# A change to a kernel

A Trainium2 kernel in raw Bass. Each change is traced through the code before it is run; then its result is given, and at the end why.

## The inputs

From the reference program:

~~~python
D_MODEL = 1024
BATCH = 1
SEQ = 1024
DEPTH = 1
SSM_WIDTH = 512
SSM_GROUP = 16
SSM_GROUPS = SSM_WIDTH // SSM_GROUP
SSM_STATE = 64
STEP_MIN = 0.001
STEP_MAX = 0.1
RET_HEADS = 4
RET_DK = 128
RET_DV = 256
RET_QK_WIDTH = RET_HEADS * RET_DK
RET_V_WIDTH = RET_HEADS * RET_DV
RET_CHUNK = 128
ROPE_BASE = 10000.0
D_FF = 4 * D_MODEL
EPS = 1e-6
IN_WIDTH = SSM_WIDTH + 2 * RET_QK_WIDTH + 2 * RET_V_WIDTH + 2 * D_MODEL
IN_SPLITS = (
    SSM_WIDTH,
    SSM_WIDTH + RET_QK_WIDTH,
    SSM_WIDTH + 2 * RET_QK_WIDTH,
    SSM_WIDTH + 2 * RET_QK_WIDTH + RET_V_WIDTH,
    SSM_WIDTH + 2 * RET_QK_WIDTH + 2 * RET_V_WIDTH,
    SSM_WIDTH + 2 * RET_QK_WIDTH + 2 * RET_V_WIDTH + D_MODEL,
)
kernel_name = "hybrid_s5_retention_gated_trunk"
_drawn_inputs = setup_inputs
def setup_inputs(seed: int = 0) -> dict:
    key = jax.random.key(seed)
    ks = jax.random.split(key, 24)
    f32 = jnp.float32
    nrm = lambda k, shape, scale: jax.random.normal(k, shape, f32) * scale
    G, P, C = SSM_GROUPS, SSM_STATE, SSM_GROUP
    x = jax.random.normal(ks[0], (BATCH, SEQ, D_MODEL), f32)
    w_in = nrm(ks[1], (DEPTH, D_MODEL, IN_WIDTH), D_MODEL ** -0.5)
    lam_re = -0.5 + nrm(ks[2], (DEPTH, G, P), 0.01)
    lam_im = math.pi * jnp.broadcast_to(jnp.arange(P, dtype=f32), (DEPTH, G, P)) + nrm(ks[3], (DEPTH, G, P), 0.01)
    b_re = nrm(ks[4], (DEPTH, G, P, C), (2.0 * C) ** -0.5)
    b_im = nrm(ks[5], (DEPTH, G, P, C), (2.0 * C) ** -0.5)
    c_re = nrm(ks[6], (DEPTH, G, C, P), (2.0 * P) ** -0.5)
    c_im = nrm(ks[7], (DEPTH, G, C, P), (2.0 * P) ** -0.5)
    d_skip = nrm(ks[8], (DEPTH, SSM_WIDTH), 1.0)
    log_step = jax.random.uniform(ks[9], (DEPTH, G), f32, math.log(STEP_MIN), math.log(STEP_MAX))
    w_glu = nrm(ks[10], (DEPTH, SSM_WIDTH, SSM_WIDTH), SSM_WIDTH ** -0.5)
    b_glu = nrm(ks[11], (DEPTH, SSM_WIDTH), 0.01)
    w_proj_ssm = nrm(ks[12], (DEPTH, SSM_WIDTH, D_MODEL), SSM_WIDTH ** -0.5)
    w_proj_ret = nrm(ks[13], (DEPTH, RET_V_WIDTH, D_MODEL), RET_V_WIDTH ** -0.5)
    w_out = nrm(ks[14], (DEPTH, D_MODEL, D_MODEL), D_MODEL ** -0.5)
    norm_mix = 1.0 + nrm(ks[15], (DEPTH, D_MODEL), 0.02)
    norm_mlp = 1.0 + nrm(ks[16], (DEPTH, D_MODEL), 0.02)
    w_up = nrm(ks[17], (DEPTH, D_MODEL, D_FF), D_MODEL ** -0.5)
    w_down = nrm(ks[18], (DEPTH, D_FF, D_MODEL), D_FF ** -0.5)
    norm_final = 1.0 + nrm(ks[19], (D_MODEL,), 0.02)
    return {"x": x, "w_in": w_in, "lam_re": lam_re, "lam_im": lam_im,
            "b_re": b_re, "b_im": b_im, "c_re": c_re, "c_im": c_im,
            "d_skip": d_skip, "log_step": log_step, "w_glu": w_glu, "b_glu": b_glu,
            "w_proj_ssm": w_proj_ssm, "w_proj_ret": w_proj_ret, "w_out": w_out,
            "norm_mix": norm_mix, "norm_mlp": norm_mlp, "w_up": w_up, "w_down": w_down,
            "norm_final": norm_final}
def setup_inputs(seed=0):
    import zlib
    import numpy as np
    out = dict(_drawn_inputs(seed))
    spreads = {}
    factors = {'lam_re': 64.0,
     'lam_im': 37.744,
     'b_re': 52.496,
     'b_im': 53.168,
     'c_re': 53.048,
     'c_im': 53.04,
     'log_step': 38.336,
     'b_glu': 45.957,
     'norm_mix': 3.938,
     'norm_mlp': 3.286,
     'norm_final': 8.182}
    for name, (base, spread) in spreads.items():
        noise = np.random.default_rng([zlib.crc32(name.encode()), seed]).standard_normal(out[name].shape)
        drawn = base * np.exp(spread * noise) if base else spread * noise
        out[name] = __import__('jax').numpy.asarray(drawn.astype(out[name].dtype))
    for name, factor in factors.items():
        out[name] = (out[name] * factor).astype(out[name].dtype)
    return out
~~~

## The kernel

This version passes the check below. Parts that the changes do not touch are left out, as marked.

~~~python
from contextlib import ExitStack
import concourse.bass as bass
from concourse import mybir
F32 = mybir.dt.float32
F32R = mybir.dt.float32r
BF16 = mybir.dt.bfloat16
I32 = mybir.dt.int32
ALU = mybir.AluOpType
ACT = mybir.ActivationFunctionType
P = 128
SEQ = 1024
D = 1024
KT = D // P
NCH = SEQ // P
HALF = 512
FF = 4096
FB = 512
N_FB = FF // FB
SSM = 512
GROUPS, STATE, CH = 32, 64, 16
T = P // CH
NT = SEQ // T
MT = SSM // P
PAIRS = GROUPS // 2
QP = PAIRS // MT
GB = 2 * QP
HEADS, DK, DV = 4, 128, 256
EPS = 1e-6
GA = MT + 2
COL_Q = SSM
COL_K = COL_Q + HEADS * DK
COL_V = COL_K + HEADS * DK
COL_G = COL_V + HEADS * DV
COL_GATE = COL_G + HEADS * DV
LD_U, LD_GATE, LD_GLU, LD_PA, LD_RET, LD_PB, LD_OUT, LD_MLP = 0, 4, 20, 22, 26, 50, 58, 66
GR_U, GR_GATE, GR_GLU, GR_PA, GR_RET, GR_PB, GR_OUT, GR_MLP = 0, 1, 5, 6, 8, 16, 18, 20
OUT_U, OUT_GATE, OUT_GLU, OUT_PA, OUT_RET, OUT_PB, OUT_OUT, OUT_MLP = 0, 8, 40, 48, 64, 128, 144, 160
SP_Z, SP_Y, SP_YA, SP_YB, SP_M, SP_Z2, SP_HID = 0, 16, 20, 28, 36, 52, 68
STEPS_FIRST, STEPS_MID, STEPS_LAST = (2, 3, 7), (1, 2, 5), (0, 1, 4)
LN2 = (0.693359375, -2.12194440e-4)
MAGIC = 12582912.0
# ... lines 42 to 53 left out
PER_BATCH = 13
PER_HEAD = 10 * NCH
class Chain:
    def __init__(self, eng, sem):
        self.eng, self.sem, self.n, self.off, self.mark = eng, sem, 0, 0, 0
    def link(self, ins):
        self.n += 1
        ins.then_inc(self.sem, 1)
        self.eng.wait_ge(self.sem, self.off + self.n)
    def enter(self, i, per):
        self.off, self.mark, self.per = i * per, self.n, per
    def leave(self, trips):
        assert self.n - self.mark == self.per, (self.n - self.mark, self.per)
        self.n += (trips - 1) * self.per
        self.off = 0
def build(nc, t):
    with ExitStack() as ctx:
        def sb(name, shape, dt=F32, where=ctx):
            return where.enter_context(nc.sbuf_tensor(name, shape, dt))
        def sem(name):
            return ctx.enter_context(nc.semaphore(name))
# ... lines 75 to 77 left out
        stage = sb("stage", [P, 2, 2 * HALF])
        w_hi = sb("w_hi", [P, 2, KT, HALF], F32R)
        w_lo = sb("w_lo", [P, 2, KT, HALF], F32R)
# ... lines 81 to 83 left out
        with ExitStack() as r:
            h_res = sb("h_res", [P, NCH, D], F32, r)
            hid_hi = sb("hid_hi", [P, FB // P, SEQ], F32R, r)
            with ExitStack() as q:
                hid_lo = sb("hid_lo", [P, FB // P, SEQ], F32R, q)
# ... lines 89 to 91 left out
        ctx.enter_context(nc.sbuf_tensor("region1", [P, 2 * KT * SEQ], F32))
# ... lines 93 to 167 left out
        with ExitStack() as r:
            m_hi = sb("m_hi", [P, KT, SEQ], F32R, r)
            m_lo = sb("m_lo", [P, KT, SEQ], F32R, r)
            ss2 = sb("ss2", [P, NCH], F32, r)
            rs2 = sb("rs2", [P, NCH], F32, r)
# ... lines 173 to 175 left out
            with ExitStack() as q:
                h_junk = sb("h_junk", [P, D], BF16, q)
                relu = sb("relu", [P, 2, HALF], F32, q)
        acc = ctx.enter_context(nc.psum_tensor("acc", [P, 4, HALF], F32))
        aux = ctx.enter_context(nc.psum_tensor("aux", [P, 4, HALF], F32))
        u_dram = nc.dram_tensor("u_dram", (MT, P, T, NT), F32, kind="Internal").ap()
        y_dram = nc.dram_tensor("y_dram", (MT, P, T, NT), F32, kind="Internal").ap()
        gate_dram = nc.dram_tensor("gate_dram", (2 * KT, P, SEQ), F32, kind="Internal").ap()
        ma_dram = nc.dram_tensor("ma_dram", (KT, P, SEQ), F32, kind="Internal").ap()
# ... lines 185 to 192 left out
        raw = [sem(f"raw{i}") for i in range(2)]
        raw_qkv = [sem(f"raw_qkv{i}") for i in range(2)]
        hi_pool = sem("hi_pool")
        w_ready = sem("w_ready")
        out_ready = sem("out_ready")
        out_free = sem("out_free")
        hi_done = sem("hi_done")
        hi_part = sem("hi_part")
        lo_done = sem("lo_done")
        chain_v = sem("chain_v")
        tick_pool = sem("tick_pool")
# ... lines 204 to 249 left out
        z2_turned = sem("z2_turned")
        squared = sem("squared")
        nf_in = sem("nf_in")
        f_ss = sem("f_ss")
        f_done = sem("f_done")
        f_rstd = sem("f_rstd")
        f_scaled = sem("f_scaled")
        f_done_pool = sem("f_done_pool")
        stored = sem("stored")
        nf = stage[:, 0, :]
        block = ctx.enter_context(nc.Block())
        @block.sync
        def _(sp):
            def load(n, src, k=2, waits=None):
                s = n % 2 if waits is None else waits[1]
                if waits is not None:
                    sp.wait_ge(w_ready, waits[0])
                elif n >= 2:
                    sp.wait_ge(w_ready, n - 1)
                sp.dma_start(stage[:, s, :].rearrange("p (k c) -> p k c", k=k), src).then_inc(raw[s], 16)
# ... lines 270 to 331 left out
            with sp.Fori(0, N_FB) as f:
                for i in range(4):
                    n = LD_MLP + i
                    load(n, w_up[:, 2 * i:2 * i + 2, bass.ds(f * FB, FB)], waits=(f * 8 + (n - 1), n % 2))
                for i in range(4):
                    n = LD_MLP + 4 + i
                    load(n, w_dn[:, bass.ds(f * (FB // P) + i, 1), :], k=1, waits=(f * 8 + (n - 1), n % 2))
            sp.wait_ge(w_ready, LD_MLP + 8 * N_FB)
            nfin = t["norm_final"]
            sp.dma_start(nf, bass.AP(tensor=nfin.tensor, offset=0, ap=[[0, P], [1, D]])).then_inc(nf_in, 16)
            for c in range(NCH):
                if c % 2 == 0 or c == NCH - 1:
                    sp.wait_ge(f_done, (c + 1) // 2 + 1)
                else:
                    sp.wait_ge(f_done_pool, c // 2 + 1)
                sp.dma_start(out_rows[:, c, :], h_res[:, c, :]).then_inc(stored, 16)
            sp.wait_ge(stored, 16 * NCH)
        @block.gpsimd
        def _(pool):
            def split(ready, count, s, slot, u0, n_done, freed=None, quiet=None):
                if freed is not None:
                    pool.wait_ge(out_ready, freed)
                pool.wait_ge(ready, count)
                if not isinstance(n_done, int):
                    pool.sem_inc(tick_pool, 1)
# ... lines 357 to 371 left out
            def regular(n, gr, i, seen, freed, quiet=None):
                split(raw[n % 2], 16 * (seen + 1), n % 2, gr % 2, 2 * i, n + 1, freed=freed if i == 0 else None,
                      quiet=quiet)
# ... lines 375 to 398 left out
            for i in range(4):
                n = LD_PB + i
                cast(raw[n % 2], 16 * (g_slot + i // 2 + 1), n % 2, GR_PB % 2, 2 * i, freed=OUT_PB - 8 if i == 0 else None)
            pool.wait_ge(lo_done, SP_YB + KT)
            for base, gr in ((LD_PB, GR_PB), (LD_OUT, GR_OUT)):
                for j in range(1 if base == LD_PB else 0, 2):
# ... lines 405 to 407 left out
            with pool.Fori(0, N_FB) as f:
                for b in range(2):
                    for i in range(4):
                        n = LD_MLP + 4 * b + i
                        split(raw[n % 2], f * 64 + 16 * (g_slot + (n - LD_PB) // 2 + 1), n % 2, (GR_MLP + b) % 2,
                              2 * i, f * 8 + (n + 1), freed=f * 24 + (OUT_MLP - 8 + 8 * b) if i == 0 else None)
            pool.wait_ge(nf_in, 16)
            for p, c in enumerate((1, 3, 5)):
                pool.wait_ge(f_scaled, p + 1)
                nc.gpsimd.tensor_tensor(h_res[:, c, :], h_res[:, c, :], nf, ALU.mult).then_inc(f_done_pool, 1)
        @block.tensor
        def _(pe):
            def three(out, s_hi, s_lo, m_hi_, m_lo_, first, last):
                nc.tensor.matmul(out, s_hi, m_hi_, start=first, stop=False)
                nc.tensor.matmul(out, s_hi, m_lo_, start=False, stop=False)
                return nc.tensor.matmul(out, s_lo, m_hi_, start=False, stop=last)
            def wait_bank(n):
                pe.wait_ge(out_free, n - 3)
# ... lines 426 to 679 left out
            def turn_z2(c):
                pe.wait_ge(z2_scaled, c + 1)
                for b in range(2):
                    n = 2 * c + b
                    if n >= 4:
                        pe.wait_ge(lo_done, SP_Z2 + n - 3)
                    for q in range(4):
                        k = 4 * b + q
                        mm = nc.tensor.transpose(aux[:, n % 4, q * P:(q + 1) * P], zb[:, c % 2, k * P:(k + 1) * P],
                                                 ident[:])
                    mm.then_inc(z2_turned, 1)
            for j in range(2):
                for c in range(NCH):
# ... lines 693 to 695 left out
                    for k in range(KT):
                        if n == OUT_OUT:
                            pe.wait_ge(lo_done, SP_M + 2 * k + 2)
                        if c == 0 and k % 2 == 0:
                            pe.wait_ge(w_ready, LD_OUT + 4 * j + k // 2 + 1)
                        mm = three(acc[:, n % 4, :], m_hi[:, k, c * P:(c + 1) * P], m_lo[:, k, c * P:(c + 1) * P],
                                   w_hi[:, slot, k, :], w_lo[:, slot, k, :], k == 0, k == KT - 1)
                    mm.then_inc(out_ready, 1)
                    if j == 1 and c >= 2:
                        turn_z2(c - 2)
            def mlp_block(f, first):
                pe.wait_ge(lo_done, SP_Z2 + 8)
                for half in range(2):
                    for q in range(FB // P):
                        n = OUT_MLP + 4 * half + q
                        slot = GR_MLP % 2
                        if first and n in (OUT_MLP + 1, OUT_MLP + 2):
                            turn_z2(NCH - 3 + n - OUT_MLP)
                        if half == 1 and q == 0:
                            pe.wait_ge(lo_done, SP_Z2 + 16)
                        pe.wait_ge(out_free, f * 24 + (n - 3))
                        for k in range(KT):
                            if half == 0 and q == 0 and k % 2 == 0:
                                pe.wait_ge(w_ready, f * 8 + (LD_MLP + k // 2 + 1))
                            mm = three(acc[:, n % 4, :], w_hi[:, slot, k, q * P:(q + 1) * P],
                                       w_lo[:, slot, k, q * P:(q + 1) * P], m_hi[:, k, half * HALF:(half + 1) * HALF],
                                       m_lo[:, k, half * HALF:(half + 1) * HALF], k == 0, k == KT - 1)
                        mm.then_inc(out_ready, 1)
                for j in range(2):
                    for c in range(NCH):
                        n = OUT_MLP + 8 + 8 * j + c
                        slot = (GR_MLP + 1) % 2
                        pe.wait_ge(out_free, f * 24 + (n - 3))
                        if j == 0 and c % 4 == 0:
                            pe.wait_ge(lo_done, f * 8 + (SP_HID + c + 4))
                        for q in range(FB // P):
                            if j == 0 and c == 0:
                                pe.wait_ge(w_ready, f * 8 + (LD_MLP + 4 + q + 1))
                            mm = three(acc[:, n % 4, :], hid_hi[:, q, c * P:(c + 1) * P],
                                       hid_lo[:, q, c * P:(c + 1) * P], w_hi[:, slot, 2 * q + j, :],
                                       w_lo[:, slot, 2 * q + j, :], q == 0, q == FB // P - 1)
                        mm.then_inc(out_ready, 1)
            mlp_block(0, True)
            with pe.Fori(1, N_FB) as f:
                mlp_block(f, False)
        @block.scalar
        def _(act):
            def hi_split(dst, src):
                nc.scalar.activation(dst, src, ACT.Copy).then_inc(hi_done, 1)
            def square_x(c):
                act.wait_ge(x_ready[c], 16)
# ... lines 747 to 988 left out
            def hi_z2(c):
                for b in range(2):
                    n = 2 * c + b
                    act.wait_ge(z2_turned, n + 1)
                    hi_split(m_hi[:, 4 * b:4 * b + 4, c * P:(c + 1) * P],
                             aux[:, n % 4, :].rearrange("p (k s) -> p k s", k=4))
            for c in range(NCH):
                act.wait_ge(out_free, OUT_OUT + NCH + c + 1)
                if c >= 1:
                    act.wait_ge(h_ss, c)
                nc.scalar.activation(h_junk[:], h_res[:, c, :], ACT.Square, accum_out=ss2[:, c:c + 1]).then_inc(h_ss, 1)
                if c >= 2:
                    hi_z2(c - 2)
            hi_z2(NCH - 2)
            hi_z2(NCH - 1)
            def mlp_block(f):
                act.wait_ge(out_free, f * 24 + OUT_MLP)
                for n in range(8):
                    half, q = n // 4, n % 4
                    act.wait_ge(out_ready, f * 24 + (OUT_MLP + n + 1))
                    act.wait_ge(lo_done, f * 8 + (SP_HID + n - 1))
                    nc.scalar.activation(relu[:, n % 2, :], acc[:, n % 4, :], ACT.Relu).then_inc(out_free, 1)
                    if n >= 1:
                        hidden_hi(f, n - 1)
                hidden_hi(f, 7)
            def hidden_hi(f, n):
                half, q = n // 4, n % 4
                act.wait_ge(squared, f * 8 + (n + 1))
                act.wait_ge(out_ready, f * 24 + (OUT_MLP - 4 + 4 * half))
                hi_split(hid_hi[:, q, half * HALF:(half + 1) * HALF], relu[:, n % 2, :])
            with act.Fori(0, N_FB) as f:
                mlp_block(f)
            for c in range(NCH):
                act.wait_ge(out_free, OUT_MLP + 24 * (N_FB - 1) + 16 + c + 1)
                if c >= 1:
                    act.wait_ge(f_ss, c)
                nc.scalar.activation(h_junk[:], h_res[:, c, :], ACT.Square, accum_out=ss2[:, c:c + 1])\
                  .then_inc(f_ss, 1)
                for s, after in ((1, 4), (3, 5), (5, 7)):
                    if c == after:
                        act.wait_ge(f_rstd, 1 if s < 4 else 2)
                        nc.scalar.activation(h_res[:, s, :], h_res[:, s, :], ACT.Copy, scale=rs2[:, s:s + 1])\
                          .then_inc(f_scaled, 1)
        @block.vector
        def _(dve):
            ch = Chain(dve, chain_v)
            link = ch.link
            V = nc.vector
            def lo_split(dst, src, hi):
                V.tensor_tensor(dst, src, hi.bitcast(F32), ALU.subtract).then_inc(lo_done, 1)
            def weight_lo(n, slot, u0, done):
# ... lines 1040 to 1505 left out
            def lo_z2(c):
                for b in range(2):
                    n = 2 * c + b
                    dve.wait_ge(hi_done, SP_Z2 + n + 1)
                    lo_split(m_lo[:, 4 * b:4 * b + 4, c * P:(c + 1) * P],
                             aux[:, n % 4, :].rearrange("p (k s) -> p k s", k=4),
                             m_hi[:, 4 * b:4 * b + 4, c * P:(c + 1) * P])
# ... lines 1513 to 1521 left out
            def mlp_block(f, last):
                dve.wait_ge(out_free, f * 24 + OUT_MLP)
                for n in range(8):
                    half, q = n // 4, n % 4
                    hs = slice(half * HALF, (half + 1) * HALF)
                    dve.wait_ge(out_free, f * 24 + (OUT_MLP + n + 1))
                    V.tensor_tensor(relu[:, n % 2, :], relu[:, n % 2, :], relu[:, n % 2, :], ALU.mult)\
                     .then_inc(squared, 1)
                    dve.wait_ge(hi_done, f * 8 + (SP_HID + n + 1))
                    lo_split(hid_lo[:, q, hs], relu[:, n % 2, :], hid_hi[:, q, hs])
                for j in range(2):
                    for c in range(NCH):
                        n = OUT_MLP + 8 + 8 * j + c
                        dve.wait_ge(out_ready, f * 24 + (n + 1))
                        hs = slice(j * HALF, (j + 1) * HALF)
                        V.tensor_tensor(h_res[:, c, hs], h_res[:, c, hs], acc[:, n % 4, :], ALU.add)\
                         .then_inc(out_free, 1)
                        if last and j == 1 and c == 4:
                            last_rstd(0, 4)
                            dve.wait_ge(f_rstd, 1)
                            dve.wait_ge(nf_in, 16)
                            last_norm(0)
                            last_norm(2)
                        if last and j == 1 and c == 6:
                            last_rstd(4, 2)
                            dve.wait_ge(f_rstd, 2)
            def last_rstd(c, n):
                dve.wait_ge(f_ss, c + n)
                rstd(rs2[:, c:c + n], ss2[:, c:c + n], D, done=f_rstd)
            def last_norm(c):
                V.scalar_tensor_tensor(out=h_res[:, c, :], in0=h_res[:, c, :], scalar=rs2[:, c:c + 1], in1=nf,
                                       op0=ALU.mult, op1=ALU.mult).then_inc(f_done, 1)
            with dve.Fori(0, N_FB - 1) as f:
                mlp_block(f, False)
            mlp_block(N_FB - 1, True)
            last_norm(4)
            last_rstd(6, 2)
            dve.wait_ge(f_rstd, 3)
            last_norm(6)
            last_norm(7)
_INS = ["x", "w_in", "lam_re", "lam_im", "b_re", "b_im", "c_re", "c_im", "d_skip", "log_step", "w_glu", "b_glu",
# ... lines 1563 to 1575 left out
def kernel(**inputs):
# ... lines 1577 to 1582 left out
    t = {name: nc.dram_tensor("in_" + name, a.shape, mybir.dt.from_np(a.dtype), kind="ExternalInput").ap()
         for name, a in arrays.items()}
    t["out"] = nc.dram_tensor("out", (1, SEQ, D), F32, kind="ExternalOutput").ap()
# ... lines 1586 to 1588 left out
~~~

## The check

Each version is built for the chip and then run in the instruction-level simulator with its race detector on. The run must end, and the outputs must be finite and agree with the reference within bounds. A version can fail by a data race, a semaphore race, a deadlock, NaN or inf, wrong values, a read of memory that it has not written, or a refusal by the build. The simulator fills memory that was never written with NaN and refuses most reads of bytes that still belong to an earlier tile.

## Change 1, to the kernel above

~~~diff
--- before.py
+++ after.py
@@ -14,8 +14,12 @@
 NCH = SEQ // P
 HALF = 512
 FF = 4096
-FB = 512
+FB = 256
 N_FB = FF // FB
+N_PLAIN = 2
+N_WIN = N_FB - N_PLAIN
+FT = FB // P
+KH = KT // 2
 SSM = 512
 GROUPS, STATE, CH = 32, 64, 16
 T = P // CH
@@ -35,7 +39,10 @@
 LD_U, LD_GATE, LD_GLU, LD_PA, LD_RET, LD_PB, LD_OUT, LD_MLP = 0, 4, 20, 22, 26, 50, 58, 66
 GR_U, GR_GATE, GR_GLU, GR_PA, GR_RET, GR_PB, GR_OUT, GR_MLP = 0, 1, 5, 6, 8, 16, 18, 20
 OUT_U, OUT_GATE, OUT_GLU, OUT_PA, OUT_RET, OUT_PB, OUT_OUT, OUT_MLP = 0, 8, 40, 48, 64, 128, 144, 160
+PLAIN_OUT = 20
+OUT_WIN = OUT_MLP + PLAIN_OUT * N_PLAIN
 SP_Z, SP_Y, SP_YA, SP_YB, SP_M, SP_Z2, SP_HID = 0, 16, 20, 28, 36, 52, 68
+DOWN_ORDER = (4, 5, 6, 7, 0, 1, 2, 3)
 STEPS_FIRST, STEPS_MID, STEPS_LAST = (2, 3, 7), (1, 2, 5), (0, 1, 4)
 LN2 = (0.693359375, -2.12194440e-4)
 MAGIC = 12582912.0
@@ -53,6 +60,7 @@
     return out
 PER_BATCH = 13
 PER_HEAD = 10 * NCH
+PER_WIN = 13
 class Chain:
     def __init__(self, eng, sem):
         self.eng, self.sem, self.n, self.off, self.mark = eng, sem, 0, 0, 0
@@ -76,16 +84,43 @@
         rs_bits = sb("rs_bits", [P, 4], I32)
         rs_tmp = sb("rs_tmp", [P, 4, 4])
         stage = sb("stage", [P, 2, 2 * HALF])
-        w_hi = sb("w_hi", [P, 2, KT, HALF], F32R)
-        w_lo = sb("w_lo", [P, 2, KT, HALF], F32R)
+        with ExitStack() as r:
+            w_hi = sb("w_hi", [P, 2, KT, HALF], F32R, r)
+            w_lo = sb("w_lo", [P, 2, KT, HALF], F32R, r)
+        with ExitStack() as r:
+            with ExitStack() as q:
+                pw_hi = sb("pw_hi", [P, KT, FB], F32R, q)
+                pw_lo = sb("pw_lo", [P, KT, FB], F32R, q)
+            with ExitStack() as q:
+                t_hi = sb("t_hi", [P, 3, KH, P], F32R, q)
+                t_lo = sb("t_lo", [P, 3, KH, P], F32R, q)
+                t_sum = sb("t_sum", [P, KH, P], F32, q)
+                c_tmp = sb("c_tmp", [P, HALF], F32, q)
+            sb("t_zone", [P, 2 * KT * FB], F32, r)
+            with ExitStack() as q:
+                s3_hi = sb("s3_hi", [P, KH, HALF], F32R, q)
+                s3_lo = sb("s3_lo", [P, KH, HALF], F32R, q)
+                s2_hi = sb("s2_hi", [P, KH, HALF], F32R, q)
+                s2_lo = sb("s2_lo", [P, KH, HALF], F32R, q)
+                s4_hi = sb("s4_hi", [P, KH, HALF], F32R, q)
+                s4_lo = sb("s4_lo", [P, KH, HALF], F32R, q)
+            s_part = sb("s_part", [P, KH, HALF], F32, r)
+            s3_sum = sb("s3_sum", [P, KH, HALF], F32, r)
+            sb("s_gap", [P, KH, HALF], F32, r)
+            s2_sum = sb("s2_sum", [P, KH, HALF], F32, r)
+            s1_sum = sb("s1_sum", [P, KH, HALF], F32, r)
+            s4_sum = sb("s4_sum", [P, KH, HALF], F32, r)
+        ctx.enter_context(nc.sbuf_tensor("region0", [P, 4 * KT * HALF], F32))
         with ExitStack() as r:
             z_hi = sb("z_hi", [P, KT, SEQ], F32R, r)
             z_lo = sb("z_lo", [P, KT, SEQ], F32R, r)
         with ExitStack() as r:
             h_res = sb("h_res", [P, NCH, D], F32, r)
-            hid_hi = sb("hid_hi", [P, FB // P, SEQ], F32R, r)
+            hid_hi = sb("hid_hi", [P, FT, SEQ], F32R, r)
+            dw_hi = sb("dw_hi", [P, 2, FT, HALF], F32R, r)
             with ExitStack() as q:
-                hid_lo = sb("hid_lo", [P, FB // P, SEQ], F32R, q)
+                hid_lo = sb("hid_lo", [P, FT, SEQ], F32R, q)
+                dw_lo = sb("dw_lo", [P, 2, FT, HALF], F32R, q)
             nmlp = sb("nmlp", [P, D], F32, r)
             sb("hid_gap", [P, D], F32, r)
             zb = sb("zb", [P, 2, D], F32, r)
@@ -174,8 +209,11 @@
                 gb_t = sb("gb_t", [P, 2, HALF], F32, q)
                 ma_t = sb("ma_t", [P, HALF], F32, q)
             with ExitStack() as q:
+                tmp = sb("tmp", [P, 3, HALF], F32, q)
+                relu = tmp
+            with ExitStack() as q:
+                sb("tmp_first", [P, 2, HALF], F32, q)
                 h_junk = sb("h_junk", [P, D], BF16, q)
-                relu = sb("relu", [P, 2, HALF], F32, q)
         acc = ctx.enter_context(nc.psum_tensor("acc", [P, 4, HALF], F32))
         aux = ctx.enter_context(nc.psum_tensor("aux", [P, 4, HALF], F32))
         u_dram = nc.dram_tensor("u_dram", (MT, P, T, NT), F32, kind="Internal").ap()
@@ -249,6 +287,15 @@
         z2_scaled = sem("z2_scaled")
         z2_turned = sem("z2_turned")
         squared = sem("squared")
+        s_raw = sem("s_raw")
+        s_cast = sem("s_cast")
+        s_done = sem("s_done")
+        pool_step = sem("pool_step")
+        t_ready = sem("t_ready")
+        dn_ready = sem("dn_ready")
+        prod = sem("prod")
+        taken = sem("taken")
+        p1_in = sem("p1_in")
         nf_in = sem("nf_in")
         f_ss = sem("f_ss")
         f_done = sem("f_done")
@@ -329,21 +376,35 @@
                         load(base + 4 * j + i, w[:, 2 * i:2 * i + 2, j * HALF:(j + 1) * HALF])
             w_up = t["w_up"][0].rearrange("(k p) c -> p k c", p=P)
             w_dn = t["w_down"][0].rearrange("(k p) c -> p k c", p=P)
-            with sp.Fori(0, N_FB) as f:
-                for i in range(4):
-                    n = LD_MLP + i
-                    load(n, w_up[:, 2 * i:2 * i + 2, bass.ds(f * FB, FB)], waits=(f * 8 + (n - 1), n % 2))
-                for i in range(4):
-                    n = LD_MLP + 4 + i
-                    load(n, w_dn[:, bass.ds(f * (FB // P) + i, 1), :], k=1, waits=(f * 8 + (n - 1), n % 2))
-            sp.wait_ge(w_ready, LD_MLP + 8 * N_FB)
+            for f in range(N_PLAIN):
+                for i in range(2):
+                    load(LD_MLP + 4 * f + i, w_up[:, KH * i:KH * i + KH, f * FB:(f + 1) * FB], k=KH)
+                for j in range(2):
+                    load(LD_MLP + 4 * f + 2 + j, w_dn[:, FT * f:FT * f + FT, j * HALF:(j + 1) * HALF])
+            def load_block(g, first):
+                for i in range(2):
+                    if first:
+                        sp.wait_ge(w_ready, LD_MLP + 4 * N_PLAIN - 1 + i)
+                    else:
+                        sp.wait_ge(dn_ready, g * 2 + (i - 1))
+                    sp.dma_start(stage[:, i, :].rearrange("p (k c) -> p k c", k=KH),
+                                 w_up[:, KH * i:KH * i + KH, bass.ds(g * FB + N_PLAIN * FB, FB)]).then_inc(raw[i], 16)
+                for j in range(2):
+                    sp.wait_ge(t_ready, g * 7 + (4 if j == 0 else 7))
+                    sp.dma_start(stage[:, j, :].rearrange("p (k c) -> p k c", k=FT),
+                                 w_dn[:, bass.ds(g * FT + N_PLAIN * FT, FT), j * HALF:(j + 1) * HALF])\
+                      .then_inc(raw[j], 16)
+            load_block(0, True)
+            with sp.Fori(1, N_WIN) as g:
+                load_block(g, False)
+            sp.wait_ge(dn_ready, 2 * N_WIN)
             nfin = t["norm_final"]
             sp.dma_start(nf, bass.AP(tensor=nfin.tensor, offset=0, ap=[[0, P], [1, D]])).then_inc(nf_in, 16)
-            for c in range(NCH):
-                if c % 2 == 0 or c == NCH - 1:
-                    sp.wait_ge(f_done, (c + 1) // 2 + 1)
+            for p, c in enumerate(DOWN_ORDER):
+                if p % 2 == 0 or p == NCH - 1:
+                    sp.wait_ge(f_done, (p + 1) // 2 + 1)
                 else:
-                    sp.wait_ge(f_done_pool, c // 2 + 1)
+                    sp.wait_ge(f_done_pool, p // 2 + 1)
                 sp.dma_start(out_rows[:, c, :], h_res[:, c, :]).then_inc(stored, 16)
             sp.wait_ge(stored, 16 * NCH)
         @block.gpsimd
@@ -405,14 +466,80 @@
                     for i in range(4):
                         n = base + 4 * j + i
                         regular(n, gr + j, i, g_slot + (n - LD_PB) // 2, OUT_PB + 8 * (gr + j - GR_PB) - 8)
-            with pool.Fori(0, N_FB) as f:
-                for b in range(2):
-                    for i in range(4):
-                        n = LD_MLP + 4 * b + i
-                        split(raw[n % 2], f * 64 + 16 * (g_slot + (n - LD_PB) // 2 + 1), n % 2, (GR_MLP + b) % 2,
-                              2 * i, f * 8 + (n + 1), freed=f * 24 + (OUT_MLP - 8 + 8 * b) if i == 0 else None)
+            def plain_split(n, dst_hi, dst_lo, done):
+                s = n % 2
+                pool.wait_ge(raw[s], 16 * (g_slot + (n - LD_PB) // 2 + 1))
+                nc.gpsimd.tensor_copy(dst_hi, stage[:, s, :]).then_inc(hi_pool, 1)
+                pool.wait_ge(hi_pool, done)
+                nc.gpsimd.tensor_tensor(dst_lo, stage[:, s, :], dst_hi.bitcast(F32), ALU.subtract)\
+                  .then_inc(w_ready, 1)
+            def flat(w):
+                return w.rearrange("p k c -> p (k c)")
+            for f in range(N_PLAIN):
+                pool.wait_ge(out_ready, OUT_MLP - 8 if f == 0 else OUT_MLP + 4)
+                for i in range(2):
+                    n = LD_MLP + 4 * f + i
+                    plain_split(n, flat(pw_hi[:, KH * i:KH * i + KH, :]), flat(pw_lo[:, KH * i:KH * i + KH, :]), n + 1)
+                if f == 0:
+                    pool.wait_ge(z2_turned, 2 * NCH)
+                for j in range(2):
+                    n = LD_MLP + 4 * f + 2 + j
+                    if f > 0:
+                        pool.wait_ge(out_ready, OUT_MLP + PLAIN_OUT * (f - 1) + 4 + 8 * (j + 1))
+                    plain_split(n, flat(dw_hi[:, j, :, :]), flat(dw_lo[:, j, :, :]), n + 1)
+            pc = Chain(pool, pool_step)
+            def win_block(g, first):
+                up = [stage[:, i, :].rearrange("p (k c) -> p k c", k=KH) for i in range(2)]
+                b11, b12 = up[0][:, :, 0:P], up[0][:, :, P:2 * P]
+                b21, b22 = up[1][:, :, 0:P], up[1][:, :, P:2 * P]
+                seen = g_slot + (LD_MLP - LD_PB) // 2 + 2 * N_PLAIN
+                def piece(i, src):
+                    slot = i % 3
+                    pool.sem_inc(tick_pool, 1)
+                    pc.link(nc.gpsimd.tensor_copy(t_hi[:, slot, :, :], src))
+                    nc.gpsimd.tensor_tensor(t_lo[:, slot, :, :], src, t_hi[:, slot, :, :].bitcast(F32), ALU.subtract)\
+                      .then_inc(t_ready, 1)
+                pool.wait_ge(raw[0], g * 32 + 16 * (seen + 1))
+                pc.link(nc.gpsimd.tensor_tensor(b12, b12, b11, ALU.subtract))
+                pool.wait_ge(raw[1], g * 32 + 16 * (seen + 1))
+                if first:
+                    pool.wait_ge(out_ready, OUT_MLP + PLAIN_OUT * (N_PLAIN - 1) + 4)
+                pc.link(nc.gpsimd.tensor_tensor(t_sum[:], b22, b12, ALU.subtract))
+                if not first:
+                    pool.wait_ge(prod, g * 7)
+                piece(0, b11)
+                piece(1, t_sum[:])
+                pool.wait_ge(t_ready, g * 7 + 1)
+                pc.link(nc.gpsimd.tensor_tensor(b11, t_sum[:], b11, ALU.subtract))
+                piece(2, b11)
+                pool.wait_ge(t_ready, g * 7 + 2)
+                pc.link(nc.gpsimd.tensor_tensor(t_sum[:], b21, t_sum[:], ALU.subtract))
+                pool.wait_ge(prod, g * 7 + 1)
+                piece(3, b12)
+                pool.wait_ge(prod, g * 7 + 2)
+                piece(4, t_sum[:])
+                pool.wait_ge(prod, g * 7 + 3)
+                piece(5, b22)
+                pool.wait_ge(prod, g * 7 + 4)
+                piece(6, b21)
+                for j in range(2):
+                    pool.wait_ge(raw[j], g * 32 + 16 * (seen + 2))
+                    if first:
+                        pool.wait_ge(out_ready, OUT_MLP + PLAIN_OUT * (N_PLAIN - 1) + 4 + 8 * (j + 1))
+                    else:
+                        pool.wait_ge(out_ready, g * 16 + (OUT_WIN - 16 + 8 * (j + 1)))
+                    hi, lo = flat(dw_hi[:, j, :, :]), flat(dw_lo[:, j, :, :])
+                    pool.sem_inc(tick_pool, 1)
+                    pc.link(nc.gpsimd.tensor_copy(hi, stage[:, j, :]))
+                    nc.gpsimd.tensor_tensor(lo, stage[:, j, :], hi.bitcast(F32), ALU.subtract).then_inc(dn_ready, 1)
+            win_block(0, True)
+            with pool.Fori(1, N_WIN) as g:
+                pc.n = 0
+                pc.enter(g, PER_WIN)
+                win_block(g, False)
+                pc.leave(N_WIN - 1)
             pool.wait_ge(nf_in, 16)
-            for p, c in enumerate((1, 3, 5)):
+            for p, c in enumerate((DOWN_ORDER[1], DOWN_ORDER[3], DOWN_ORDER[5])):
                 pool.wait_ge(f_scaled, p + 1)
                 nc.gpsimd.tensor_tensor(h_res[:, c, :], h_res[:, c, :], nf, ALU.mult).then_inc(f_done_pool, 1)
         @block.tensor
@@ -703,41 +830,67 @@
                     mm.then_inc(out_ready, 1)
                     if j == 1 and c >= 2:
                         turn_z2(c - 2)
-            def mlp_block(f, first):
-                pe.wait_ge(lo_done, SP_Z2 + 8)
+            def down(n0, h0, waits, order):
+                for j in range(2):
+                    for p, c in enumerate(order):
+                        n = n0 + 8 * j + p
+                        pe.wait_ge(out_free, n - 3)
+                        if j == 0 and p % 4 == 0:
+                            pe.wait_ge(lo_done, h0 + 2 + p // 2)
+                        if p == 0:
+                            pe.wait_ge(*waits[j])
+                        for q in range(FT):
+                            mm = three(acc[:, p % 4, :], hid_hi[:, q, c * P:(c + 1) * P],
+                                       hid_lo[:, q, c * P:(c + 1) * P], dw_hi[:, j, q, :], dw_lo[:, j, q, :],
+                                       q == 0, q == FT - 1)
+                        mm.then_inc(out_ready, 1)
+            def plain_block(f):
+                n0 = OUT_MLP + PLAIN_OUT * f
+                if f == 0:
+                    pe.wait_ge(lo_done, SP_Z2 + 8)
                 for half in range(2):
-                    for q in range(FB // P):
-                        n = OUT_MLP + 4 * half + q
-                        slot = GR_MLP % 2
-                        if first and n in (OUT_MLP + 1, OUT_MLP + 2):
+                    for q in range(FT):
+                        n = n0 + FT * half + q
+                        if f == 0 and n in (OUT_MLP + 1, OUT_MLP + 2):
                             turn_z2(NCH - 3 + n - OUT_MLP)
-                        if half == 1 and q == 0:
+                        if f == 0 and half == 1 and q == 0:
                             pe.wait_ge(lo_done, SP_Z2 + 16)
-                        pe.wait_ge(out_free, f * 24 + (n - 3))
+                        pe.wait_ge(out_free, n - 3)
                         for k in range(KT):
-                            if half == 0 and q == 0 and k % 2 == 0:
-                                pe.wait_ge(w_ready, f * 8 + (LD_MLP + k // 2 + 1))
-                            mm = three(acc[:, n % 4, :], w_hi[:, slot, k, q * P:(q + 1) * P],
-                                       w_lo[:, slot, k, q * P:(q + 1) * P], m_hi[:, k, half * HALF:(half + 1) * HALF],
+                            if half == 0 and q == 0 and k % KH == 0:
+                                pe.wait_ge(w_ready, LD_MLP + 4 * f + k // KH + 1)
+                            mm = three(acc[:, n % 4, :], pw_hi[:, k, q * P:(q + 1) * P],
+                                       pw_lo[:, k, q * P:(q + 1) * P], m_hi[:, k, half * HALF:(half + 1) * HALF],
                                        m_lo[:, k, half * HALF:(half + 1) * HALF], k == 0, k == KT - 1)
                         mm.then_inc(out_ready, 1)
-                for j in range(2):
-                    for c in range(NCH):
-                        n = OUT_MLP + 8 + 8 * j + c
-                        slot = (GR_MLP + 1) % 2
-                        pe.wait_ge(out_free, f * 24 + (n - 3))
-                        if j == 0 and c % 4 == 0:
-                            pe.wait_ge(lo_done, f * 8 + (SP_HID + c + 4))
-                        for q in range(FB // P):
-                            if j == 0 and c == 0:
-                                pe.wait_ge(w_ready, f * 8 + (LD_MLP + 4 + q + 1))
-                            mm = three(acc[:, n % 4, :], hid_hi[:, q, c * P:(c + 1) * P],
-                                       hid_lo[:, q, c * P:(c + 1) * P], w_hi[:, slot, 2 * q + j, :],
-                                       w_lo[:, slot, 2 * q + j, :], q == 0, q == FB // P - 1)
-                        mm.then_inc(out_ready, 1)
-            mlp_block(0, True)
-            with pe.Fori(1, N_FB) as f:
-                mlp_block(f, False)
+                down(n0 + 4, SP_HID + 4 * f, [(w_ready, LD_MLP + 4 * f + 3 + j) for j in range(2)], range(NCH))
+            def win_block(g, first):
+                a = {"A11": (m_hi[:, 0:KH, 0:HALF], m_lo[:, 0:KH, 0:HALF]),
+                     "A12": (m_hi[:, KH:KT, 0:HALF], m_lo[:, KH:KT, 0:HALF]),
+                     "A22": (m_hi[:, KH:KT, HALF:SEQ], m_lo[:, KH:KT, HALF:SEQ]),
+                     "S1": (m_hi[:, 0:KH, HALF:SEQ], m_lo[:, 0:KH, HALF:SEQ]),
+                     "S2": (s2_hi, s2_lo), "S3": (s3_hi, s3_lo), "S4": (s4_hi, s4_lo)}
+                if first:
+                    pe.wait_ge(s_done, 8)
+                else:
+                    pe.wait_ge(taken, g * 7)
+                for i, name in enumerate(("A11", "S2", "S3", "S1", "A22", "S4", "A12")):
+                    pe.wait_ge(t_ready, g * 7 + (i + 1))
+                    if i == 4:
+                        pe.wait_ge(p1_in, g + 1)
+                    if i > 4:
+                        pe.wait_ge(taken, g * 7 + (i - 4))
+                    for k in range(KH):
+                        mm = three(aux[:, i % 4, :], t_hi[:, i % 3, k, :], t_lo[:, i % 3, k, :],
+                                   a[name][0][:, k, :], a[name][1][:, k, :], k == 0, k == KH - 1)
+                    mm.then_inc(prod, 1)
+                down(g * 16 + OUT_WIN, g * 4 + (SP_HID + 4 * N_PLAIN), [(dn_ready, g * 2 + (1 + j)) for j in range(2)],
+                     DOWN_ORDER)
+            for f in range(N_PLAIN):
+                plain_block(f)
+            win_block(0, True)
+            with pe.Fori(1, N_WIN) as g:
+                win_block(g, False)
         @block.scalar
         def _(act):
             def hi_split(dst, src):
@@ -1001,33 +1154,59 @@
                     hi_z2(c - 2)
             hi_z2(NCH - 2)
             hi_z2(NCH - 1)
-            def mlp_block(f):
-                act.wait_ge(out_free, f * 24 + OUT_MLP)
-                for n in range(8):
-                    half, q = n // 4, n % 4
-                    act.wait_ge(out_ready, f * 24 + (OUT_MLP + n + 1))
-                    act.wait_ge(lo_done, f * 8 + (SP_HID + n - 1))
+            def hidden_hi(n, src, q, half):
+                act.wait_ge(squared, n + 1)
+                hi_split(hid_hi[:, q, half * HALF:(half + 1) * HALF], src)
+            def s_hi(n, dst, src):
+                act.wait_ge(s_raw, n)
+                nc.scalar.activation(dst, src, ACT.Copy).then_inc(s_cast, 1)
+            def plain_block(f):
+                n0 = OUT_MLP + PLAIN_OUT * f
+                act.wait_ge(out_free, n0)
+                for n in range(4):
+                    act.wait_ge(out_ready, n0 + n + 1)
+                    act.wait_ge(lo_done, SP_HID + 4 * f + n - 1)
                     nc.scalar.activation(relu[:, n % 2, :], acc[:, n % 4, :], ACT.Relu).then_inc(out_free, 1)
                     if n >= 1:
-                        hidden_hi(f, n - 1)
-                hidden_hi(f, 7)
-            def hidden_hi(f, n):
-                half, q = n // 4, n % 4
-                act.wait_ge(squared, f * 8 + (n + 1))
-                act.wait_ge(out_ready, f * 24 + (OUT_MLP - 4 + 4 * half))
-                hi_split(hid_hi[:, q, half * HALF:(half + 1) * HALF], relu[:, n % 2, :])
-            with act.Fori(0, N_FB) as f:
-                mlp_block(f)
-            for c in range(NCH):
-                act.wait_ge(out_free, OUT_MLP + 24 * (N_FB - 1) + 16 + c + 1)
-                if c >= 1:
-                    act.wait_ge(f_ss, c)
-                nc.scalar.activation(h_junk[:], h_res[:, c, :], ACT.Square, accum_out=ss2[:, c:c + 1])\
+                        hidden_hi(4 * f + n - 1, relu[:, (n - 1) % 2, :], (n - 1) % FT, (n - 1) // FT)
+                hidden_hi(4 * f + 3, relu[:, 1, :], 1, 1)
+            plain_block(0)
+            for u in range(2):
+                s_hi(3 + u, s2_hi[:, 2 * u:2 * u + 2, :], s2_sum[:, 2 * u:2 * u + 2, :])
+            for u in range(2):
+                s_hi(5 + u, s3_hi[:, 2 * u:2 * u + 2, :], s3_sum[:, 2 * u:2 * u + 2, :])
+            plain_block(1)
+            act.wait_ge(s_raw, 8)
+            for u in range(2):
+                nc.scalar.activation(m_hi[:, 2 * u:2 * u + 2, HALF:SEQ], s1_sum[:, 2 * u:2 * u + 2, :], ACT.Copy)\
+                  .then_inc(s_cast, 1)
+            for u in range(2):
+                act.wait_ge(s_done, 5 + u)
+                nc.scalar.activation(s4_hi[:, 2 * u:2 * u + 2, :], s4_sum[:, 2 * u:2 * u + 2, :], ACT.Copy)\
+                  .then_inc(s_cast, 1)
+            def win_block(g, first):
+                h0 = g * 4 + 4 * N_PLAIN
+                act.wait_ge(prod, g * 7 + 1)
+                act.wait_ge(lo_done, h0 + SP_HID)
+                nc.scalar.activation(tmp[:, 0, :], aux[:, 0, :], ACT.Copy).then_inc(p1_in, 1)
+                act.wait_ge(out_ready, g * 16 + OUT_WIN)
+                for i, (src, q, half) in enumerate(((c_tmp[:], 1, 1), (tmp[:, 2, :], 0, 1), (tmp[:, 1, :], 1, 0),
+                                                    (tmp[:, 0, :], 0, 0))):
+                    hidden_hi(h0 + i, src, q, half)
+            win_block(0, True)
+            with act.Fori(1, N_WIN) as g:
+                win_block(g, False)
+            for p, c in enumerate(DOWN_ORDER):
+                act.wait_ge(out_free, OUT_WIN + 16 * (N_WIN - 1) + 8 + p + 1)
+                if p >= 1:
+                    act.wait_ge(f_ss, p)
+                nc.scalar.activation(h_junk[:], h_res[:, c, :], ACT.Square, accum_out=ss2[:, p:p + 1])\
                   .then_inc(f_ss, 1)
                 for s, after in ((1, 4), (3, 5), (5, 7)):
-                    if c == after:
+                    if p == after:
+                        r = DOWN_ORDER[s]
                         act.wait_ge(f_rstd, 1 if s < 4 else 2)
-                        nc.scalar.activation(h_res[:, s, :], h_res[:, s, :], ACT.Copy, scale=rs2[:, s:s + 1])\
+                        nc.scalar.activation(h_res[:, r, :], h_res[:, r, :], ACT.Copy, scale=rs2[:, s:s + 1])\
                           .then_inc(f_scaled, 1)
         @block.vector
         def _(dve):
@@ -1519,41 +1698,128 @@
                     lo_z2(c - 2)
             lo_z2(NCH - 2)
             lo_z2(NCH - 1)
-            def mlp_block(f, last):
-                dve.wait_ge(out_free, f * 24 + OUT_MLP)
-                for n in range(8):
-                    half, q = n // 4, n % 4
+            def raw_pair(x, u):
+                return x[:, 2 * u:2 * u + 2, :]
+            def z_pair(w, kh, half, u):
+                return w[:, KH * kh + 2 * u:KH * kh + 2 * u + 2, half * HALF:(half + 1) * HALF].bitcast(F32)
+            def form_s1(u):
+                link(V.tensor_tensor(raw_pair(s1_sum, u), z_pair(m_hi, 0, 1, u), z_pair(m_hi, 1, 1, u), ALU.add))
+                link(V.tensor_tensor(raw_pair(s_part, u), z_pair(m_lo, 0, 1, u), z_pair(m_lo, 1, 1, u), ALU.add))
+                V.tensor_tensor(raw_pair(s1_sum, u), raw_pair(s1_sum, u), raw_pair(s_part, u), ALU.add).then_inc(s_raw, 1)
+            def form_s2(u):
+                dve.wait_ge(s_raw, 1 + u)
+                link(V.tensor_tensor(raw_pair(s2_sum, u), raw_pair(s1_sum, u), z_pair(m_hi, 0, 0, u), ALU.subtract))
+                V.tensor_tensor(raw_pair(s2_sum, u), raw_pair(s2_sum, u), z_pair(m_lo, 0, 0, u), ALU.subtract)\
+                 .then_inc(s_raw, 1)
+            def form_s3(u):
+                link(V.tensor_tensor(raw_pair(s3_sum, u), z_pair(m_hi, 0, 0, u), z_pair(m_hi, 0, 1, u), ALU.subtract))
+                link(V.tensor_tensor(raw_pair(s_part, u), z_pair(m_lo, 0, 0, u), z_pair(m_lo, 0, 1, u), ALU.subtract))
+                V.tensor_tensor(raw_pair(s3_sum, u), raw_pair(s3_sum, u), raw_pair(s_part, u), ALU.add).then_inc(s_raw, 1)
+            def form_s4(u):
+                dve.wait_ge(s_raw, 3 + u)
+                link(V.tensor_tensor(raw_pair(s4_sum, u), z_pair(m_hi, 1, 0, u), z_pair(m_lo, 1, 0, u), ALU.add))
+                V.tensor_tensor(raw_pair(s4_sum, u), raw_pair(s4_sum, u), raw_pair(s2_sum, u), ALU.subtract)\
+                 .then_inc(s_raw, 1)
+            def s_lo(n, dst, src, hi):
+                dve.wait_ge(s_cast, n)
+                V.tensor_tensor(dst, src, hi.bitcast(F32), ALU.subtract).then_inc(s_done, 1)
+            def lo_s1(u):
+                s_lo(5 + u, m_lo[:, 2 * u:2 * u + 2, HALF:SEQ], raw_pair(s1_sum, u), m_hi[:, 2 * u:2 * u + 2, HALF:SEQ])
+            def lo_s(n, hi, lo, src, u):
+                s_lo(n, lo[:, 2 * u:2 * u + 2, :], raw_pair(src, u), hi[:, 2 * u:2 * u + 2, :])
+            def down(n0, order):
+                for j in range(2):
+                    for p, c in enumerate(order):
+                        n = n0 + 8 * j + p
+                        dve.wait_ge(out_ready, n + 1)
+                        hs = slice(j * HALF, (j + 1) * HALF)
+                        V.tensor_tensor(h_res[:, c, hs], h_res[:, c, hs], acc[:, p % 4, :], ALU.add)\
+                         .then_inc(out_free, 1)
+                        yield j, p
+            def plain_block(f):
+                n0 = OUT_MLP + PLAIN_OUT * f
+                dve.wait_ge(out_free, n0)
+                for n in range(4):
+                    q, half = n % FT, n // FT
                     hs = slice(half * HALF, (half + 1) * HALF)
-                    dve.wait_ge(out_free, f * 24 + (OUT_MLP + n + 1))
+                    dve.wait_ge(out_free, n0 + n + 1)
                     V.tensor_tensor(relu[:, n % 2, :], relu[:, n % 2, :], relu[:, n % 2, :], ALU.mult)\
                      .then_inc(squared, 1)
-                    dve.wait_ge(hi_done, f * 8 + (SP_HID + n + 1))
+                    dve.wait_ge(hi_done, SP_HID + 4 * f + n + 1)
                     lo_split(hid_lo[:, q, hs], relu[:, n % 2, :], hid_hi[:, q, hs])
-                for j in range(2):
-                    for c in range(NCH):
-                        n = OUT_MLP + 8 + 8 * j + c
-                        dve.wait_ge(out_ready, f * 24 + (n + 1))
-                        hs = slice(j * HALF, (j + 1) * HALF)
-                        V.tensor_tensor(h_res[:, c, hs], h_res[:, c, hs], acc[:, n % 4, :], ALU.add)\
-                         .then_inc(out_free, 1)
-                        if last and j == 1 and c == 4:
-                            last_rstd(0, 4)
-                            dve.wait_ge(f_rstd, 1)
-                            dve.wait_ge(nf_in, 16)
-                            last_norm(0)
-                            last_norm(2)
-                        if last and j == 1 and c == 6:
-                            last_rstd(4, 2)
-                            dve.wait_ge(f_rstd, 2)
+                    if f == 0 and n < 2:
+                        form_s1(n)
+                    if f == 0 and n >= 2:
+                        form_s2(n - 2)
+                    if f == 1 and n < 2:
+                        for u in range(2):
+                            lo_s(2 * n + u + 1, (s2_hi, s3_hi)[n], (s2_lo, s3_lo)[n], (s2_sum, s3_sum)[n], u)
+                for j, p in down(n0 + 4, range(NCH)):
+                    if f == 0 and p % 4 == 3:
+                        (form_s3, form_s4)[j](p // 4)
+                    if f == 1 and j == 0 and p in (2, 5):
+                        lo_s1(p // 4)
+                    if f == 1 and j == 1 and p in (2, 5):
+                        lo_s(7 + p // 4, s4_hi, s4_lo, s4_sum, p // 4)
+            def win_block(g, last):
+                h0, n0 = g * 4 + 4 * N_PLAIN, g * 7
+                x, u, w, v = [tmp[:, i, :] for i in range(3)] + [c_tmp[:]]
+                def add(dst, src, bank):
+                    V.tensor_tensor(dst, src, aux[:, bank, :], ALU.add).then_inc(taken, 1)
+                def square(c, n):
+                    dve.wait_ge(taken, n0 + n)
+                    V.scalar_tensor_tensor(out=c, in0=c, scalar=0.0, in1=c, op0=ALU.max, op1=ALU.mult)\
+                     .then_inc(squared, 1)
+                def lo(i, src, q, half):
+                    hs = slice(half * HALF, (half + 1) * HALF)
+                    dve.wait_ge(hi_done, h0 + (SP_HID + i + 1))
+                    lo_split(hid_lo[:, q, hs], src, hid_hi[:, q, hs])
+                dve.wait_ge(p1_in, g + 1)
+                dve.wait_ge(prod, n0 + 2)
+                add(u, x, 1)
+                dve.wait_ge(prod, n0 + 3)
+                dve.wait_ge(taken, n0 + 1)
+                add(w, u, 2)
+                dve.wait_ge(prod, n0 + 4)
+                dve.wait_ge(taken, n0 + 2)
+                add(v, w, 3)
+                add(u, u, 3)
+                square(v, 3)
+                dve.wait_ge(prod, n0 + 5)
+                add(w, w, 0)
+                square(w, 5)
+                lo(0, v, 1, 1)
+                dve.wait_ge(prod, n0 + 6)
+                add(u, u, 1)
+                square(u, 6)
+                lo(1, w, 0, 1)
+                dve.wait_ge(prod, n0 + 7)
+                add(x, x, 2)
+                square(x, 7)
+                lo(2, u, 1, 0)
+                lo(3, x, 0, 0)
+                for j, p in down(g * 16 + OUT_WIN, DOWN_ORDER):
+                    if last and j == 1 and p == 4:
+                        last_rstd(0, 4)
+                        dve.wait_ge(f_rstd, 1)
+                        dve.wait_ge(nf_in, 16)
+                        last_norm(0)
+                        last_norm(2)
+                    if last and j == 1 and p == 6:
+                        last_rstd(4, 2)
+                        dve.wait_ge(f_rstd, 2)
             def last_rstd(c, n):
                 dve.wait_ge(f_ss, c + n)
                 rstd(rs2[:, c:c + n], ss2[:, c:c + n], D, done=f_rstd)
-            def last_norm(c):
-                V.scalar_tensor_tensor(out=h_res[:, c, :], in0=h_res[:, c, :], scalar=rs2[:, c:c + 1], in1=nf,
+            def last_norm(p):
+                c = DOWN_ORDER[p]
+                V.scalar_tensor_tensor(out=h_res[:, c, :], in0=h_res[:, c, :], scalar=rs2[:, p:p + 1], in1=nf,
                                        op0=ALU.mult, op1=ALU.mult).then_inc(f_done, 1)
-            with dve.Fori(0, N_FB - 1) as f:
-                mlp_block(f, False)
-            mlp_block(N_FB - 1, True)
+            for f in range(N_PLAIN):
+                plain_block(f)
+            with dve.Fori(0, N_WIN - 1) as g:
+                win_block(g, False)
+            win_block(N_WIN - 1, True)
             last_norm(4)
             last_rstd(6, 2)
             dve.wait_ge(f_rstd, 3)
~~~

### Trace

1. Diff by hunk.
 - Constants: FB 256, N_FB 16, N_PLAIN 2, N_WIN 14, FT 2, KH 4, OUT_WIN = 160+40 = 200, DOWN_ORDER, PER_WIN 13.
 - Memory: `w_hi/w_lo` share "region0" with `pw_*`, `t_*`, `c_tmp`, `s*_hi/lo`, `s*_sum`. `dw_hi/dw_lo` take half of the old `hid` space. `tmp` (3 slots) replaces `relu`, and `h_junk` moves.
 - Semaphores: s_raw, s_cast, s_done, pool_step, t_ready, dn_ready, prod, taken, p1_in.
 - SP: plain loads, `load_block`, final store order. Pool: `plain_split`, `win_block`. PE: `down`, `plain_block`, `win_block` on aux banks. ACT and DVE: matching blocks, sum formation, reordered final norm.

2. Space. Old `w_hi`+`w_lo` = 2·32 KiB. `t_zone` is 16 KiB and holds either pw (8+8) or t (6+6+2+2). Six 8 KiB s tiles bring it to 64 KiB, equal to region0. `hid_hi`+`dw_hi` = 8+8 = the old 16 KiB, likewise lo. `tmp` is 6 KiB = old h_junk+relu. There is no growth.

3. Aliases of region0. pw lies on `w_hi` slot 0, last read by OUT j=0; Pool waits `out_ready, OUT_MLP - 8` = 152. s1_sum and s_part lie on slot 1 bytes; DVE writes them after `out_free` 161, beyond the OUT matmuls. t tiles lie on pw; the first t_sum write waits `out_ready` 160+20+4 = 184, the last up product of plain 1. c_tmp is written only after prod 4.

4. Inner aliases: s_part=s3_hi, s3_sum=s3_lo, gap=s2_hi, s2_sum=s2_lo, s1_sum=s4_hi, s4_sum=s4_lo. Does a cast destroy a live sum? s_raw order is s1:1,2; s2:3,4; s3:5,6; s4:7,8. `s_hi(5+u)` overwrites s_part pair u after form_s3(u) read it. s2_lo overwrites s2_sum in block 1, after form_s4 in block 0, behind DVE's wait on `hi_done` 73, which follows `squared` 5. s4_hi pair u waits `s_done, 5 + u`, which is `lo_s1(u)`, the last reader of s1_sum. The lo writes are in place, element on element. All close.

5. S1 replaces A21 in m_hi. ACT reaches it after plain 1, where it waited out_ready 184, so PE has read A21; `s_raw, 8` covers DVE's form_s3. m_lo follows at s_cast 5, 6. s_done runs s2:1,2, s3:3,4, s1:5,6, s4:7,8, and PE waits 8.

6. Is m_lo settled when form_s1(0) reads it? Its last writer is lo_z2(7), DVE too, with no direct link. ACT's first relu waits lo_done only to 67. However, DVE later waits `hi_done` 69, which follows `squared` 1 from a later DVE instruction, and form_s1's first op is linked before the m_lo read. The Trainium skill, in the PSUM page, calls the VectorE queue strict FIFO, and in the VectorE page says the next op waits for the pipe and one intervening op removes the stale read. Closed by the wait on `hi_done` 69, which follows the square, and by the link's wait.

7. Algebra. T1=B12−B11; T2=B22−T1; b11 becomes T2−B11 = B22−B12 = T3; t_sum becomes B21−T2 = −T4. Products: P1, S2T2, S3T3, S1T1, −A22T4, S4B22, A12B21. DVE forms u=U2, w=U3, v=U3+P5=C22, u=U4, w=C21, u=C12, x=C11. Indices (q,half) = (1,1), (0,1), (1,0), (0,0) agree in ACT and DVE. `max` then `mult` gives relu squared.

8. aux banks for i=0..6: 0,1,2,3,0,1,2. Bank 0 reuse waits `p1_in, g + 1`; i=5 waits taken 7g+1 (bank 1 read); i=6 waits 7g+2 (bank 2 read). The next block waits 7g, and seven adds are counted. ACT reads bank 0 while DVE starts at bank 1 after p1_in. These two reads share no bank.

9. t slots i%3: pieces 3,4,5,6 wait prod 7g+1..4, the former users 0,1,2,3. For g=1, piece 0 waits prod 7. Overwriting b11 waits t_ready 7g+1, and t_sum waits 7g+2. The t_sum write at the next g precedes the prod wait, yet PE does not read t_sum; its Pool reader was long finished, since raw for g needs dn_ready.

10. Pool chain count: b12, t_sum, two pieces, b11, piece, t_sum, four pieces, two downs = 13. With g=1, off=13 and n=1..13; the assertion holds.

11. stage and raw. Plain loads 66..73 use the ordinary `n - 1` wait. Block 0 waits w_ready 73, 74. At g=1 the waits are dn_ready 1, 2. Down loads wait t_ready 7g+4 (b11, b12 finished) and 7g+7. seen = g_slot+12, equal to the count for loads 72, 73; then two loads per slot per g, 32. `nf` into stage waits dn_ready 28. Hidden `split` lines leave the hi_pool base unseen; `regular` passes n+1, as does the new call.

12. dw and hid. dw_lo lies on `zb`, exactly its 8 KiB; Pool waits `z2_turned, 2 * NCH`. PE reaches turn_z2(7) at n=162 needing only pw, so there is no cycle. hid_lo overlaps nmlp, whose use precedes z2_turned. dw rewrite waits: plain 1 at 172, 180; win 0 at 192, 200; g=1 at 208, 216; g=13 at 400, 408. Each equals the end of that half's down pass.

13. Output counts. Plain adds 4 relus + 16 downs = 20, win adds 16. Down starts 164, 184, 200 are all 0 mod 4, so `p % 4` keeps bank order. lo_done h0+2 precedes the first four chunks: half 0 in plain, half 1 in win with DOWN_ORDER, agreeing with lo order. hid_hi rewriting in win waits out_ready 200+16g.

14. tmp. x is rewritten after lo_done h0+SP_HID, i.e. all earlier lo reads. u, w, v are rewritten after DVE's own waits on the casts. h_junk sits on slot 2: final use waits out_free 200+208+9, after every hidden op. Early use overlaps ma_t, consumed before OUT products exist.

15. Deadlock test. DVE block 1 waits s_cast 1..4; ACT issues those between plain blocks needing only s_raw 6, from DVE block 0. s_cast 7 needs s_done 5, set at j=0, p=2. No cycle appears.

16. Tail. ss2 and rs2 are indexed by p, rows by DOWN_ORDER[p]; f_done 1..5 serves p=0,2,4,6,7 and f_done_pool serves p=1,3,5. Pool and ACT use the same rows.

17. Legality. Pool touches SBUF only; `add` has one PSUM input; matmul N=512 is one bank; F32R tiles are written as F32R.

18. Weighing. No fault remains. The riskiest access is S1 overwriting A21 in m_hi, closed by `act.wait_ge(s_raw, 8)` after out_ready 184. Some doubt stays on the hidden hi_pool count and on rounding from the seven-product scheme. The forecast is that the version passes.

Verdict before the run: it passes the check (chance of passing: 80 in 100).

### Result

The version passed the check. It also gave the right result on a Trainium2 chip.

## Why change 1 passed

A near version deadlocked:

~~~text
DeadlockException: Deadlock detected!
simulate(): machine quiescent with 29 timeline(s) still parked — deadlock:
  core 0 I-4990: parked on SemWait { wait: SyncWait { sync_type: semaphore, id: 197, ant_name: Some("t_ready"), wait_mode: sem_ge_reg, wait_value: None, wait_reg: Some("PE_tmp_4987") }, receive_overhead_ns: 29 }
  core 0 I-673: parked on SemWait { wait: SyncWait { sync_type: semaphore, id: 196, ant_name: Some("pool_step"), wait_mode: sem_ge_reg, wait_value: None, wait_reg: Some("Pool_tmp_670") }, receive_overhead_ns: 8 }
[cut]
~~~

From that version to this one:

~~~diff
--- before.py
+++ after.py
@@ -535,4 +535,5 @@
             win_block(0, True)
             with pool.Fori(1, N_WIN) as g:
+                pc.n = 0
                 pc.enter(g, PER_WIN)
                 win_block(g, False)
~~~

The easiest break is Pool's `pc` chain at the boundary between `win_block(0, True)` and the loop. `link` waits for `self.off + self.n`, and `enter` sets `off` to `i * per` without clearing `n`. The straight-line block makes 13 links, so `pool_step` is 13 and `n` is 13 when the loop begins at g = 1, where `off` is 13.

With `pc.n = 0`, the first link waits for 14, exactly the total after its own increment. The last trip, g = 13, has `off` 169 and ends at 182, which is 14 · 13.

The near version lacks only that line. Its first loop link, the `b12` subtraction, would wait for 13 + 14 = 27 while `pool_step` can reach only 14. The message shows a Pool register wait parked on `pool_step`, likely this one. The PE wait on `t_ready` is likely the wait for 8: only 7 pieces have been posted, and piece 0 of g = 1 comes after the stuck link.

The assertion in `leave` cannot catch this. It checks `self.n - self.mark`, and 26 − 13 is also 13. The rule comes from the code of `Chain`; the message confirms it.

The trace in hindsight. The forecast was right. Step 10 covers the deciding place: 13 links per block, `off` 13 and `n` 1 to 13 at g = 1, so the first wait is 14. It uses the reset without quoting `pc.n = 0`. Its mention that the assertion holds adds no protection, since the assertion also holds without the reset.

The recounted values in steps 9, 11, 12 and 13 agree with the code.

Step 11 left the `hi_pool` base open, and parts of steps 12 and 14 (the uses of `nmlp` and `ma_t`) rest on left-out lines. The passing run settles the doubts of step 18 about `hi_pool` and the rounding of the seven products for this check; the chip run also gave the right result.

To carry over. When a loop's first trip is peeled off and a counting helper adds an `i * per` offset, work out the first wait inside the loop against the total already posted. A check on links per trip does not reveal a base that was counted twice.
